# A change to a kernel

A Trainium2 kernel in raw Bass. Each change is traced through the code before it is run; then its result is given, and at the end why.

## The inputs

From the reference program:

~~~python
D_MODEL = 1024
BATCH = 1
SEQ = 512
DEPTH = 2
CHUNK = 64
N_META = 16
EPS = 1e-6
NEG_INF = -1e30
FFN_RESIDUAL = 0.5
D_FF = 2816
D_CONV = 512
CONV_WIDTH = 3
D_SSM = 512
SSM_GROUP = 16
SSM_GROUPS = D_SSM // SSM_GROUP
SSM_STATE = 64
DT_MIN = 0.001
DT_MAX = 0.1
D_IN_EVEN = 3 * D_CONV + D_SSM
D_MIX_EVEN = D_CONV + D_SSM
N_HEADS = 16
N_KV_HEADS = 4
Q_PER_KV = N_HEADS // N_KV_HEADS
HEAD_DIM = 64
D_QKV = (N_HEADS + 2 * N_KV_HEADS) * HEAD_DIM
WINDOW = 128
WINDOW_CHUNKS = WINDOW // CHUNK
N_EVEN = (DEPTH + 1) // 2
N_ODD = DEPTH // 2
kernel_name = 'hybrid_conv_s5_swa_macaron_trunk'
~~~

The reference program's inputs, by name, type and shape:

~~~text
x: float32 [1, 512, 1024]
meta_tokens: float32 [16, 1024]
norm_ff1: float32 [2, 1024]
ff1_w_gate: float32 [2, 1024, 2816]
ff1_w_up: float32 [2, 1024, 2816]
ff1_w_down: float32 [2, 2816, 1024]
norm_mix: float32 [2, 1024]
even_w_in: float32 [1, 1024, 2048]
conv_w: float32 [1, 3, 512]
ssm_lambda_re: float32 [1, 32, 64]
ssm_lambda_im: float32 [1, 32, 64]
ssm_log_step: float32 [1, 32]
ssm_b_re: float32 [1, 32, 64, 16]
ssm_b_im: float32 [1, 32, 64, 16]
ssm_c_re: float32 [1, 32, 16, 64]
ssm_c_im: float32 [1, 32, 16, 64]
ssm_d: float32 [1, 512]
glu_w: float32 [1, 512, 512]
glu_b: float32 [1, 512]
even_w_out: float32 [1, 1024, 1024]
attn_w_qkv: float32 [1, 1024, 1536]
attn_q_norm: float32 [1, 64]
attn_k_norm: float32 [1, 64]
attn_sinks: float32 [1, 16]
attn_w_o: float32 [1, 1024, 1024]
norm_ff2: float32 [2, 1024]
ff2_w_gate: float32 [2, 1024, 2816]
ff2_w_up: float32 [2, 1024, 2816]
ff2_w_down: float32 [2, 2816, 1024]
~~~

## The kernel

This version passes the check below. Parts that the changes do not touch are left out, as marked.

~~~python
import math
from contextlib import ExitStack
import concourse.bass as bass
from concourse import mybir
F32 = mybir.dt.float32
F32R = mybir.dt.float32r
I32 = mybir.dt.int32
ALU = mybir.AluOpType
ACT = mybir.ActivationFunctionType
AX_X = mybir.AxisListType.X
P = 128
ARENA = 11300
BLK = 16
UNITW = BLK * P
def trunk_program(nc, a, out, stop=None):
    SEQ, DM = a["x"].shape[1], a["x"].shape[2]
    META = a["meta_tokens"].shape[0]
    L = META + SEQ
    KD = DM // P
    DFF = a["ff1_w_gate"].shape[2]
    NF = DFF // P
    PART = [12, NF - 12]
# ... lines 23 to 29 left out
    NT = SEQ // P
    NH = a["attn_sinks"].shape[1]
    HD = a["attn_q_norm"].shape[1]
    NKV = (a["attn_w_qkv"].shape[2] // HD - NH) // 2
    QP = NH // NKV
    CH = 64
    NC = SEQ // CH
    KEYS = P + META + 1
# ... lines 38 to 44 stand in the diff
    MIX = (FU, FJ)
    GLU = (MIX[0] + 2 * KC, MIX[1] + 4 * KC)
    WOUT = (GLU[0] + 1, GLU[1] + KC)
    FF.append((WOUT[0] + KD // 2, WOUT[1] + KD))
    FF.append((FF[1][0] + FU, FF[1][1] + FJ))
    ATT = (FF[2][0] + FU, FF[2][1] + FJ)
    WO = (ATT[0] + 2 + NKV, ATT[1] + 2 * NKV)
    FF.append((WO[0] + KD // 2, WO[1] + KD))
# ... lines 53 to 58 left out
    REAL = (META, SEQ, 1)
# ... lines 60 to 62 left out
    with ExitStack() as ctx:
        def sb(name, shape, dt=F32):
            return ctx.enter_context(nc.sbuf_tensor(name, shape, dt))
        def sem(name):
            return ctx.enter_context(nc.semaphore(name))
# ... lines 68 to 70 left out
        act_h = sb("act_h", [P, PART[0], L], F32R)
        act_l = sb("act_l", [P, PART[0], L], F32R)
        raw = sb("raw", [P, 2, UNITW])
# ... lines 74 to 79 left out
        q_squares = t_bs[:].rearrange("p b n -> p (b n)")[:, 0:2 * SEQ]
# ... lines 81 to 90 left out
        ps = ctx.enter_context(nc.psum_tensor("ps", [P, 8, 512], F32))
        tabs = nc.dram_tensor("ssm_tables", (KC, P, GT * (T + 1) * H + 2 * P * GT + 3 * GT * NCH), F32, kind="Internal").ap()
        def carve(sizes):
            at, got = 0, []
            for n in sizes:
                got.append(arena[:, at:at + n])
                at += n
            assert at <= ARENA, at
# ... lines 99 to 107 left out
        assert DM <= 2 * G * H
# ... lines 109 to 113 left out
        assert 3 * WCL <= NT * DM
# ... lines 115 to 121 left out
        bl = tab[:, WCL + WP:WCL + 2 * WP].rearrange("p (g n) -> p g n", g=GT)
        krow = bl
        cos_t, sin_t, rho_t = (tab[:, WCL + 2 * WP + k * WC:WCL + 2 * WP + (k + 1) * WC] for k in range(3))
        uc4 = uc.rearrange("p (g n) -> p g n", g=GT)
        yc = uc
        u_g = u_c.rearrange("p (g c) -> p g c", g=GT)
        blt_g = blt.rearrange("p (g n) -> p g n", g=GT)
        kloc_g = kloc.rearrange("p (g n) -> p g n", g=GT)
# ... lines 130 to 136 stand in the diff
        vs = vs.rearrange("p (j n) -> p j n", j=NT)
        vm = vm.rearrange("p (g c n) -> p g c n", g=NKV, c=2)
        bias = bias.rearrange("p (b v h n) -> p b v h n", b=2, v=2, h=2)
        s_all = s_all.rearrange("p (b k n) -> p b k n", b=2, k=4)
        pn_m = pn_m.rearrange("p (b n) -> p b n", b=2)
        stat = stat.rearrange("p (b k n) -> p b k n", b=2, k=3)
# ... lines 143 to 149 stand in the diff
        x_landed, vec_landed, par_landed, sink_landed = [sem(f"x_landed{t}") for t in range(NT + 1)], sem("vec_landed"), sem("par_landed"), sem("sink_landed")
        lam_landed, gate_split = sem("lam_landed"), [sem("gate_high"), sem("gate_low")]
        tok_sq, tok_r, r_diag = sem("tok_sq"), sem("tok_r"), sem("r_diag")
        consts = sem("consts")
        init_full, init_evac = sem("init_full"), sem("init_evac")
        silu_done = [sem(f"silu_done{n}") for n in range(4)]
        gated = [sem(f"gated{n}") for n in range(4)]
        act_h_done = [sem(f"act_h_done{n}") for n in range(4)]
        act_ready = [sem(f"act_ready{n}") for n in range(4)]
        sq_done, ssq_step, xh_done, x_ready = sem("sq_done"), sem("ssq_step"), sem("xh_done"), sem("x_ready")
        ssum_full, var_ready, sd_ready, r_ready = sem("ssum_full"), sem("var_ready"), sem("sd_ready"), sem("r_ready")
        prep = sem("prep")
        piece_out, trig_out = [sem("piece_out0"), sem("piece_out1")], sem("trig_out")
        tab_landed, kloc_landed = sem("tab_landed"), [sem("kloc_zero"), sem("kloc_landed")]
        dve_mix = sem("dve_mix")
        xf, xe, yf, ye = sem("xbank_full"), sem("xbank_evac"), sem("ybank_full"), sem("ybank_evac")
        yah_done, ya_ready = sem("yah_done"), sem("ya_ready")
        z_step = sem("z_step")
        z_ready, yth_done, yt_ready = sem("z_ready"), sem("yth_done"), sem("yt_ready")
        krow_ready = sem("krow_ready")
        yb_prod, ybh_done, yb_ready = sem("yb_prod"), sem("ybh_done"), sem("yb_ready")
# ... lines 171 to 177 stand in the diff
        fin_full, fin_evac, fin_half, out_done = sem("fin_full"), sem("fin_evac"), [sem("fin_half0"), sem("fin_half1")], sem("out_done")
        block = ctx.enter_context(nc.Block())
        count = {}
        def scaled(m):
            return m + 1 if m < 4 else m
        def wait(eng, s, v):
            if not isinstance(v, int) or v > 0:
                eng.wait_ge(s, v)
        def windows(x, t):
            first, second = slice(0, CH), slice(CH, P)
            at = [(va[:, t, :], slice(0, P)), (vs[CH:P, t, :], first)]
            return at + ([(vs[0:CH, t + 1, :], second)] if t + 1 < NT else [])
        def span(col):
            c0, nh, nb = col
            return slice(c0, c0 + nb * nh)
# ... lines 193 to 197 left out
        def _(pool):
            g = nc.gpsimd
            made = [0]
            def const(ins):
                ins.then_inc(consts, 1)
# ... lines 203 to 205 left out
            const(g.affine_select(out=ident[:], in_=ident[:], compare_op=ALU.not_equal, fill=1.0, base=0,
# ... lines 207 to 213 left out
            assert made[0] == 8
            n_par = 0
            pool.wait_ge(raw_landed[0], 32)
            for half in range(2):
                rows = slice(half * ST, (half + 1) * ST)
# ... lines 219 to 222 left out
                cols = slice(half * ST, (half + 1) * ST)
# ... lines 224 to 229 left out
            assert n_par + 2 == 10
            steps = [0]
            def did(ins):
                ins.then_inc(prep, 1)
# ... lines 234 to 359 left out
            for hf in range(KC // 2):
# ... lines 361 to 392 left out
                for f2 in range(2):
                    for at, buf in ((0, cbuf), (WC, sbuf_), (2 * WC, rbuf)):
                        pool.dma_start(tabs[2 * hf + f2, :, WCL + 2 * WP + at:WCL + 2 * WP + at + WC], buf[:, f2 * WC:(f2 + 1) * WC]).then_inc(trig_out, 16)
# ... lines 396 to 398 left out
            def table(ft, x_a, row_a, x_b, row_b, lo, n, at):
# ... lines 400 to 410 left out
                tt(buf, buf, ptmp[:, 0:w], ALU.subtract)
                pool.dma_start(tabs[ft, :, at:at + w], buf).then_inc(piece_out[m % 2], 16)
# ... lines 413 to 436 left out
            did(g.memset(k_all[:, :, CH + SEQ + META:KROW], 0.0))
# ... lines 438 to 444 left out
            tt(d0[:, 0:P], d1, d0[:, 0:P], ALU.subtract)
            ts(d0[CH:P, 0:P], d0[CH:P, 0:P], 2.0 ** (-16.0 / NH), ALU.mult)
# ... lines 447 to 450 left out
            def group_bias(g_):
                b = g_ % 2
                for hh in range(2):
                    slope = -(2.0 ** (-8.0 * (QP * g_ + hh + 1) / NH))
                    ts(bias[:, b, 0, hh, 0:P + META], dist, slope, ALU.mult)
                    ts(bias[:, b, 1, hh, CH:P + META], dist[:, CH:P + META], slope, ALU.mult)
                for t in range(2):
                    rows = slice(t * CH, (t + 1) * CH)
                    for v_ in range(2):
                        did(g.tensor_copy(bias[rows, b, v_, :, KEYS - 1], sink_t[rows, QP * g_ + 2 * t:QP * g_ + 2 * t + 2]))
# ... lines 461 to 470 stand in the diff
                wait(sp, wl_ready, c - 1 + 2 * i)
                for src, b0, nk in sources:
                    m = src.shape[2]
                    sp.dma_start(raw[:, c % 2, b0 * P:b0 * P + nk * m].rearrange("p (k m) -> p k m", k=nk), src).then_inc(raw_landed[c % 2], 16)
            def by_rows(w):
                return w.rearrange("(k p) f -> p k f", p=P)
            def ffn_loads(n):
# ... lines 478 to 502 left out
            for i in range(KC):
                for s, (c0, c1) in enumerate(((3 * DC, 2 * DC), (0, DC))):
                    load_unit(MIX[0] + s, i, [(w_in[:, :, c0 + i * P:c0 + (i + 1) * P], 0, KD), (w_in[:, :, c1 + i * P:c1 + (i + 1) * P], KD, KD)])
# ... lines 506 to 516 left out
            kv = slice(NH * HD, (NH + 2 * NKV) * HD)
            for n in range(2):
                load_unit(ATT[0] + n, 0, [(w_qkv[:, 4 * n + 2 * m:4 * n + 2 * m + 2, kv], 2 * m * 4, 2) for m in range(2)])
            with sp.Fori(0, NKV // 2) as i:
# ... lines 521 to 528 left out
            for d in range(KD - 1):
                sp.wait_ge(fin_evac, d + 1)
                sp.dma_start(by_token(0, d), arena[:, d * SEQ:(d + 1) * SEQ].rearrange("p (t f) -> p t f", t=NT)).then_inc(out_done, 16)
            for hf in range(2):
                sp.wait_ge(fin_half[hf], 1)
                at = (KD - 1) * SEQ + hf * SEQ // 2
                sp.dma_start(by_token(hf * NT // 2, KD - 1)[:, 0:NT // 2, :], arena[:, at:at + SEQ // 2].rearrange("p (t f) -> p t f", t=NT // 2)).then_inc(out_done, 16)
            sp.wait_ge(out_done, 16 * (KD + 1))
        @block.tensor
        def _(pe):
            def mm3(pair, slot, blocks, x_h, x_l, k0, col, before_last=None, n_last=1):
                c0, nh, nb = col
                n = len(blocks)
                for k, b in enumerate(blocks):
                    if k == n - n_last and before_last:
                        before_last()
                    for q, (w, x) in enumerate(((wh, x_h), (wh, x_l), (wl, x_h))):
                        for hf in range(nb):
                            last = nc.tensor.matmul(ps[:, 2 * pair + hf, 0:nh], w[:, slot, b * P:(b + 1) * P],
                                                    x[:, k0 + k, c0 + hf * nh:c0 + (hf + 1) * nh],
                                                    start=(k == 0 and q == 0), stop=(k == n - 1 and q == 2))
                return last
            def token_sums(m, col):
                c0, nh, nb = col
# ... lines 553 to 556 left out
            def x_job(u, j, pair, slot, blocks, col, m=None, new_unit=True):
                if new_unit:
                    pe.wait_ge(wl_ready, u + 1)
                wait(pe, tile_evac, j - 1)
# ... lines 561 to 564 left out
                mm3(pair, slot, blocks, xh, xl, 0, col, before).then_inc(tile_full, 1)
            def output_tile(d):
                pe.wait_ge(tile_evac, FF[3][1] + FJ - KD + d + 1)
# ... lines 568 to 572 left out
            def first_job(col):
                c0, nh, nb = col
# ... lines 575 to 581 left out
                last.then_inc(tile_full, 1)
            def ffn(n, col):
                m = FFNORM[n]
                u0, j0 = FF[n]
                done = 0
                for part, nf in enumerate(PART):
                    def gate_up(i, m=None):
                        for s in range(2):
                            u, j = u0 + s + 2 * i, j0 + 2 * s + 4 * i
                            if m == 0 and s == 0:
                                first_job(col)
                                first_scale()
                                pe.wait_ge(wl_ready, 1)
# ... lines 595 to 607 left out
                    def down(i):
                        for s in range(2):
                            pe.wait_ge(wl_ready, u0 + s + 2 * i + 1)
                            pe.wait_ge(tile_evac, j0 + s + 2 * i - 1)
                            pe.wait_ge(act_ready[n], done - 1)
                            mm3(s, (u0 + s) % 2, range(nf), act_h, act_l, 0, col,
                                lambda: pe.wait_ge(act_ready[n], done)).then_inc(tile_full, 1)
# ... lines 615 to 675 left out
            def mixer(i, m=None):
# ... lines 677 to 686 left out
                pe.wait_ge(tile_evac, j + 1)
# ... lines 688 to 725 left out
            pe.wait_ge(wl_ready, GLU[0] + 1)
            for k in range(KC):
                j = GLU[1] + k
                pe.wait_ge(tile_evac, j - 1)
                pe.wait_ge(yt_ready, KC)
                mm3(k % 2, GLU[0] % 2, range(k, KC * KC, KC), act_h, act_l, 2 * KC, ALL).then_inc(tile_full, 1)
            def project(u0, j0, col, inputs):
                with pe.Fori(0, KD // 4) as i:
                    for s in range(2):
                        for n in range(2):
                            if n == 0:
                                pe.wait_ge(wl_ready, u0 + s + 2 * i + 1)
                            pe.wait_ge(tile_evac, j0 + 2 * s + n + 4 * i - 1)
                            for sm, c in inputs[0]:
                                pe.wait_ge(sm, c)
                            mm3(n, (u0 + s) % 2, range(n * KD, (n + 1) * KD), act_h, act_l, 0, col,
                                lambda: pe.wait_ge(*inputs[1]), inputs[2]).then_inc(tile_full, 1)
# ... lines 743 to 745 left out
            u0, j0 = ATT
            KVW = 2 * NKV * HD
            token_tiles = [(4, 0, META)] + [((5, 6, 7, 0)[t], META + t * P, P) for t in range(NT)]
            def key_value(n, bank, c0, width):
                slot = (u0 + n) % 2
                for k in range(n * KD // 2, (n + 1) * KD // 2):
                    if bank == 4:
                        pe.wait_ge(x_ready, KD * 4 + k + 1)
                    for q, (x, w) in enumerate(((xh, wh), (xl, wh), (xh, wl))):
                        last = nc.tensor.matmul(ps[0:width, bank, 0:KVW], x[:, k, c0:c0 + width], w[:, slot, k % 4 * KVW:(k % 4 + 1) * KVW],
# ... lines 756 to 763 left out
            pe.wait_ge(wl_ready, u0 + 1)
            for t, tile_at in enumerate(token_tiles):
# ... lines 766 to 769 left out
            pe.wait_ge(wl_ready, u0 + 2)
            for tile_at in token_tiles:
                key_value(1, *tile_at).then_inc(kv_full, 1)
            def query_part(g, t, half):
                slot = (u0 + g) % 2
                if half == 0:
                    if t == 0:
                        pe.wait_ge(wl_ready, u0 + 2 + g + 1)
# ... lines 778 to 784 stand in the diff
                    for q, (w, x) in enumerate(((wh, xh), (wh, xl), (wl, xh))):
                        last = nc.tensor.matmul(ps[:, 2 + t, :], w[:, slot, b * P:(b + 1) * P], x[:, k, c0:c0 + width],
                                                start=(k == 0 and q == 0), stop=(k == KD - 1 and q == 2))
                if half:
                    last.then_inc(tile_full, 1)
            def query_sums(g):
                pe.wait_ge(hn_sq, 2 * g + 2)
                pe.wait_ge(tile_evac, j0 + 2 * g + 2)
                for c in range(NC):
                    last = nc.tensor.matmul(ps[:, 3, 2 * c:2 * c + 2], q_squares[:, c * P:(c + 1) * P], pair_ones[:, 0:P:HD], start=True, stop=True)
                last.then_inc(hn_sum, 1)
            def keys_t():
                pe.wait_ge(key_ready, NT + 1)
                for b in range(2):
                    nc.tensor.transpose(ps[:, 1, b * META:(b + 1) * META], r[0:META, b * P:(b + 1) * P], ident[0:META, 0:META])
                    for t in range(NT):
                        at = t % 2 * 256 + b * P
                        last = nc.tensor.transpose(ps[:, 6 + b, t * P:(t + 1) * P], (t_a, t_c)[t // 2][:, at:at + P], ident[:])
                    last.then_inc(kt_full, 1)
            def scores(n):
                g, j = divmod(n, NT)
                if j == 0:
                    pe.wait_ge(qn_step, QSTEPS * (g + 1))
                    pe.wait_ge(kt_act, g // 2 + 1)
                    pe.wait_ge(kt_dve, 1 + (g + 1) // 2)
                wait(pe, s_evac, n)
                for c in range(2):
                    at = (2 * j + c) * CH
                    for hh in range(2):
                        rows = slice(hh * HD, (hh + 1) * HD)
                        q_in = q_hat[rows, g % 2, 2 * j + c, :, :].rearrange("p t n -> p (t n)")
                        o = ps[:, 4 + hh, c * KEYS:(c + 1) * KEYS]
                        nc.tensor.matmul(o[:, 0:P], q_in, k_all[rows, g, at:at + P], start=True, stop=True)
                        last = nc.tensor.matmul(o[:, P:KEYS], q_in, k_all[rows, g, CH + SEQ:CH + SEQ + META + 1], start=True, stop=True)
# ... lines 819 to 826 left out
            def values(n):
# ... lines 828 to 830 left out
                wait(pe, ol_done, n - 1)
                for c, x in enumerate((vs, va)):
# ... lines 833 to 841 left out
            query_sums(0)
# ... lines 843 to 846 left out
            scores(1)
            query_part(1, 1, 1)
            def out_part(d, k0, k1):
                c0, width, _ = REAL
                for k in range(k0, k1):
                    b = d % 2 * KD + k
                    for q, (w, x) in enumerate(((wh, act_h), (wh, act_l), (wl, act_h))):
# ... lines 854 to 876 stand in the diff
                out_part(d, KD - 2, KD).then_inc(tile_full, 1)
            for d in range(4, KD):
# ... lines 879 to 885 stand in the diff
            def split_high(c, i, jobs):
                act.wait_ge(raw_landed[c % 2], 32 * (c // 2 + 1) + 32 * i)
                wait(act, tile_full, jobs)
                nc.scalar.activation(wh[:, c % 2, :], raw[:, c % 2, :], ACT.Copy).then_inc(wh_ready, 1)
            def norm_input(m, d, col, evacuated):
                cols = span(col)
                act.wait_ge(*evacuated)
                nc.scalar.activation(sq[:, cols], h[:, d, cols], ACT.Square).then_inc(sq_done, 1)
                scaled_high(m, d, col)
            def scaled_high(m, d, col):
                cols = span(col)
                nc.scalar.activation(xh[:, d, cols], h[:, d, cols], ACT.Copy,
# ... lines 898 to 902 left out
            def output_tile(d):
                act.wait_ge(fin_full, d + 1)
                nc.scalar.activation(arena[:, d * SEQ:(d + 1) * SEQ], ps[:, 4 + d % 4, :], ACT.Copy).then_inc(fin_evac, 1)
            def ffn(n, col):
                m = FFNORM[n]
                u0, j0 = FF[n]
                cols = span(col)
                done = 0
                for part, nf in enumerate(PART):
                    def gate_up(i, first=False):
                        for s in range(2):
                            j, k = j0 + 2 * s + 4 * i, done + s + 2 * i
                            split_high(u0 + s + 1, i, j)
                            if first and s == 0 and n:
                                root_mean(m, col)
                            act.wait_ge(tile_evac, j + 1)
                            nc.scalar.activation(t_b[:, cols], t_a[:, cols], ACT.Silu).then_inc(silu_done[n], 1)
                            act.wait_ge(gated[n], k + 1)
                            nc.scalar.activation(act_h[:, s + 2 * i, cols], t_c[:, cols], ACT.Copy).then_inc(act_h_done[n], 1)
# ... lines 922 to 925 left out
                    j0 += 2 * nf
                    done += nf
                    def down(i, last=False):
                        for s in range(2):
                            if not (last and s == 1):
                                split_high(u0 + s + 1, i, j0 + s + 2 * i)
                            if part == 1 and n == 3 and 2 * i + s:
                                output_tile(2 * i + s - 1)
                            if part == 1 and n < 3:
                                norm_input(m + 1, s + 2 * i, col, (tile_evac, j0 + s + 2 * i + 1))
# ... lines 936 to 956 left out
            nc.scalar.activation(act_l[0:META, 2 * NT:2 * NT + 2, 0:512], v_meta[0:META, :].rearrange("p (b n) -> p b n", b=2), ACT.Square, accum_out=tok[0:META, 0, NT:NT + 1]).then_inc(tok_sq, 1)
            for t in range(NT):
                act.wait_ge(x_landed[t], 16)
                nc.scalar.activation(act_l[:, 2 * t:2 * t + 2, 0:512], v_xs[:, t, :].rearrange("p (b n) -> p b n", b=2), ACT.Square, accum_out=tok[:, 0, t:t + 1]).then_inc(tok_sq, 1)
            act.wait_ge(raw_landed[0], 32)
            GW = KD * P
            nc.scalar.activation(wh[:, 0, 0:GW], raw[:, 0, 0:GW], ACT.Copy).then_inc(gate_split[0], 1)
# ... lines 964 to 967 left out
            for d in range(KD):
                scaled_high(0, d, ALL)
                if d == KD // 2:
                    nc.scalar.activation(wh[:, 0, GW:2 * GW], raw[:, 0, GW:2 * GW], ACT.Copy).then_inc(wh_ready, 1)
            act.wait_ge(tok_r, 2)
            for t in range(NT):
                nc.scalar.activation(t_c[:, t * P:(t + 1) * P], ident[:], ACT.Copy, scale=tok[:, 1, t:t + 1]).then_inc(r_diag, 1)
            nc.scalar.activation(t_b[0:META, 0:META], ident[0:META, 0:META], ACT.Copy, scale=tok[0:META, 1, NT:NT + 1]).then_inc(r_diag, 1)
# ... lines 976 to 981 left out
            def y_high(i):
                act.wait_ge(ye, 4 * i + 4)
                nc.scalar.activation(act_h[:, 2 * KC + i, :], y_t, ACT.Copy).then_inc(yth_done, 1)
            def mixer(i, first):
# ... lines 986 to 992 left out
                nc.scalar.activation(uc4[0:NCH].rearrange("c g (t h) -> c t g h", t=T),
                                     X[0:NCH, :].rearrange("c (t g h) -> c t g h", t=T, g=GT), ACT.Copy).then_inc(xe, 1)
# ... lines 995 to 997 left out
                nc.scalar.activation(blt, X, ACT.Copy).then_inc(xe, 1)
                split_high(MIX[0] + 2, i, j + 2)
                act.wait_ge(dve_mix, 5 * i + 5)
                nc.scalar.activation(act_h[:, i, :], t_a[:], ACT.Copy).then_inc(yah_done, 1)
# ... lines 1002 to 1007 left out
            for k in range(KC):
                act.wait_ge(tile_full, GLU[1] + k + 1)
                nc.scalar.activation(halves(t_b, ALL), banks(2 * (k % 2), ALL), ACT.Sigmoid,
                                     bias=vec[:, V_GLUB + k:V_GLUB + k + 1]).then_inc(tile_evac, 1)
                act.wait_ge(yb_prod, k + 1)
                nc.scalar.activation(act_h[:, KC + k, :], t_a[:], ACT.Copy).then_inc(ybh_done, 1)
# ... lines 1014 to 1022 left out
            u0, j0 = ATT
# ... lines 1024 to 1027 left out
            for n, (bank, width) in enumerate(((4, META), (5, P), (6, P), (7, P), (0, P))):
                act.wait_ge(kv_full, n + 1)
                wait(act, key_sum, n - 1)
                nc.scalar.activation(t_b[0:width, n % 2 * KW:(n % 2 + 1) * KW], ps[0:width, bank, 0:KW], ACT.Square).then_inc(key_sq, 1)
                if n == 0:
                    act.wait_ge(tok_ready, 1)
                    for c in range(4):
                        rows = slice(c * 32, c * 32 + META)
                        last = nc.scalar.activation(vm[rows, :, c // 2, c % 2 * HD:(c % 2 + 1) * HD], ps[0:META, bank, KW:2 * KW].rearrange("p (g n) -> p g n", g=NKV),
                                                    ACT.Copy, scale=toks[0:META, 0, 0:1])
                else:
                    for out_v, rows in windows(None, n - 1):
                        last = nc.scalar.activation(out_v, ps[rows, bank, KW:2 * KW], ACT.Copy, scale=toks[rows, 0, n:n + 1])
                last.then_inc(value_evac, 1)
            split_high(u0 + 3, 0, 0)
            def query_tile(g, t):
                act.wait_ge(tile_full, j0 + 2 * g + t + 1)
                wait(act, hn_sum, g)
                if g == 0:
                    act.wait_ge(key_ready, NT + 1)
                by_chunk = lambda x: x.rearrange("p (c n) -> p c n", c=NC)
                nc.scalar.activation(q_squares.rearrange("p (c t n) -> p c t n", c=NC, t=2)[:, :, t, :], by_chunk(ps[:, 2 + t, :]), ACT.Square).then_inc(hn_sq, 1)
                if g >= 2:
                    act.wait_ge(s_full, NT * (g - 1))
                nc.scalar.activation(q_hat[:, g % 2, :, t, :], by_chunk(ps[:, 2 + t, :]), ACT.Copy, scale=vec[:, V_QN:V_QN + 1]).then_inc(tile_evac, 1)
            def key_tile(g):
                act.wait_ge(kt_full, g // 2 + 1)
                for half in range(2):
                    last = nc.scalar.activation(k_all[half * HD:(half + 1) * HD, g, CH:CH + SEQ], ps[0:HD, 6 + g // 2, :], ACT.Copy, scale=vec[0:HD, V_KN:V_KN + 1])
                last.then_inc(kt_act, 1)
            def exps(n):
                st = stat[:, n % 2]
                act.wait_ge(nm_ready, n + 1)
                for k in range(4):
                    p = s_all[:, n % 2, k, 0:KEYS]
                    last = nc.scalar.activation(p, p, ACT.Exp, bias=st[:, 0, k:k + 1], accum_out=st[:, 1, k:k + 1])
                last.then_inc(es_ready, 1)
            def probs(n):
                act.wait_ge(pt_full, n + 1)
                nc.scalar.activation(p_w, ps[:, 6, :], ACT.Copy).then_inc(pw_evac, 1)
            def out_high(n):
                g, j = divmod(n, NT)
                act.wait_ge(o_full, n + 1)
                nc.scalar.activation(act_h[:, 2 * g:2 * g + 2, META + j * P:META + (j + 1) * P].rearrange("p t (c n) -> p t c n", c=2),
                                     ps[:, n % 2, 0:2 * P].rearrange("p (c t n) -> p t c n", c=2, t=2), ACT.Copy).then_inc(oh_done, 1)
# ... lines 1073 to 1075 left out
            split_high(u0 + 4, 0, j0 + 2)
# ... lines 1077 to 1080 left out
            exps(1)
            for n in range(NB):
                g = n // NT
                probs(n)
                if n + 2 < NB:
                    exps(n + 2)
                if g + 2 < NKV and n % 2 == 1:
                    query_tile(g + 2, n % NT // 2)
# ... lines 1089 to 1097 stand in the diff
            last = (KD - 1) * SEQ
            nc.scalar.activation(arena[:, last + SEQ // 2:last + SEQ], ps[:, 4, SEQ // 2:SEQ], ACT.Copy).then_inc(fin_half[1], 1)
        @block.vector
        def _(dve):
            v = nc.vector
            def split_low(c, i):
                dve.wait_ge(wh_ready, c + 2 * i + 1)
                v.tensor_tensor(wl[:, c % 2, :], raw[:, c % 2, :], wh[:, c % 2, :].bitcast(F32), ALU.subtract).then_inc(wl_ready, 1)
# ... lines 1106 to 1115 left out
            def scaled_low(m, d, col):
# ... lines 1117 to 1119 left out
                v.scalar_tensor_tensor(xl[:, d, cols], h[:, d, cols], gain, xh[:, d, cols].bitcast(F32), ALU.mult, ALU.subtract).then_inc(x_ready, 1)
            def rms(m, col):
                cols = span(col)
                dve.wait_ge(ssum_full, m + 1)
                v.tensor_scalar(halves(sq, col), banks(4, col), 1.0 / DM, EPS, ALU.mult, ALU.add).then_inc(var_ready, 1)
# ... lines 1125 to 1127 left out
            def residual(d, j, pair, scale, m, col):
                dve.wait_ge(tile_full, j + 1)
                hd = halves(h[:, d, :], col)
                v.scalar_tensor_tensor(hd, tile(pair, col), scale, hd, ALU.mult, ALU.add).then_inc(tile_evac, 1)
                if m is not None:
                    norm_input(m, d, col)
            def ffn(n, col):
                m = FFNORM[n]
                u0, j0 = FF[n]
                cols = span(col)
                done = 0
                for part, nf in enumerate(PART):
                    def gate_up(i, first=False):
                        for s in range(2):
                            j, k = j0 + 2 * s + 4 * i, done + s + 2 * i
                            split_low(u0 + s + 1, i)
                            if first and s == 0:
                                rms(m, col) if n else first_scale()
                            dve.wait_ge(tile_full, j + 1)
                            v.tensor_tensor(halves(t_a, col), tile(0, col), halves(r, col), ALU.mult).then_inc(tile_evac, 1)
                            dve.wait_ge(tile_full, j + 2)
                            wait(dve, act_ready[n], k)
                            v.tensor_tensor(halves(t_c, col), tile(1, col), halves(r, col), ALU.mult).then_inc(tile_evac, 1)
                            dve.wait_ge(tile_evac, j + 2)
# ... lines 1152 to 1154 left out
                            v.tensor_tensor(act_l[:, s + 2 * i, cols], t_c[:, cols], act_h[:, s + 2 * i, cols].bitcast(F32), ALU.subtract).then_inc(act_ready[n], 1)
# ... lines 1156 to 1189 left out
            v.tensor_scalar(tok[0:META, 0, NT:NT + 1], tok[0:META, 0, NT:NT + 1], 1.0 / DM, EPS, ALU.mult, ALU.add).then_inc(var_ready, 1)
# ... lines 1191 to 1194 left out
            v.tensor_tensor(wl[:, 0, 0:GW], raw[:, 0, 0:GW], wh[:, 0, 0:GW].bitcast(F32), ALU.subtract).then_inc(gate_split[1], 1)
# ... lines 1196 to 1200 left out
            dve.wait_ge(wh_ready, 1)
            v.tensor_tensor(wl[:, 0, GW:2 * GW], raw[:, 0, GW:2 * GW], wh[:, 0, GW:2 * GW].bitcast(F32), ALU.subtract).then_inc(wl_ready, 1)
# ... lines 1203 to 1216 left out
            def step_mix(ins, n):
                ins.then_inc(dve_mix, 1)
# ... lines 1219 to 1236 left out
            def y_low(i):
# ... lines 1238 to 1242 left out
                v.tensor_tensor(act_l[:, 2 * KC + i, :], y_t, act_h[:, 2 * KC + i, :].bitcast(F32), ALU.subtract).then_inc(yt_ready, 1)
            def mixer(i, first):
# ... lines 1245 to 1252 left out
                dve.wait_ge(tile_full, j + 1)
                v.tensor_tensor(halves(u_t, ALL), tile(0, ALL), halves(r, ALL), ALU.mult).then_inc(tile_evac, 1)
                dve.wait_ge(tile_full, j + 2)
                v.tensor_tensor(halves(t_b, ALL), tile(1, ALL), halves(r, ALL), ALU.mult).then_inc(tile_evac, 1)
                if not first:
                    y_low(i - 1)
                dve.wait_ge(tile_full, j + 3)
                v.tensor_tensor(halves(t_a, ALL), tile(0, ALL), halves(r, ALL), ALU.mult).then_inc(tile_evac, 1)
                dve.wait_ge(tile_evac, j + 3)
# ... lines 1262 to 1269 left out
                split_low(MIX[0] + 2, i)
                dve.wait_ge(tile_full, j + 4)
                v.tensor_tensor(halves(t_a, ALL), tile(1, ALL), halves(r, ALL), ALU.mult).then_inc(tile_evac, 1)
                dve.wait_ge(tile_evac, j + 4)
                v.tensor_tensor(t_a[:], t_a[:], t_c[:], ALU.mult).then_inc(dve_mix, 1)
                dve.wait_ge(yah_done, i + 1)
                v.tensor_tensor(act_l[:, i, :], t_a[:], act_h[:, i, :].bitcast(F32), ALU.subtract).then_inc(ya_ready, 1)
# ... lines 1277 to 1285 left out
            split_low(WOUT[0], 0)
            for k in range(KC):
                wait(dve, yb_prod, k)
                v.tensor_tensor(t_c[:], act_h[:, 2 * KC + k, :].bitcast(F32), act_l[:, 2 * KC + k, :].bitcast(F32), ALU.add).then_inc(dve_mix, 1)
                dve.wait_ge(dve_mix, 5 * KC + k + 1)
                dve.wait_ge(tile_evac, GLU[1] + k + 1)
                v.tensor_tensor(t_a[:], t_b[:], t_c[:], ALU.mult).then_inc(yb_prod, 1)
                dve.wait_ge(ybh_done, k + 1)
                v.tensor_tensor(act_l[:, KC + k, :], t_a[:], act_h[:, KC + k, :].bitcast(F32), ALU.subtract).then_inc(yb_ready, 1)
            def project(u0, j0, col, m):
                clear_sums(m)
                with dve.Fori(0, KD // 4) as i:
                    for s in range(2):
                        split_low(u0 + s + 1, i)
                        for n in range(2):
                            residual(2 * s + n + 4 * i, j0 + 2 * s + n + 4 * i, n, 1.0, m, col)
# ... lines 1302 to 1304 left out
            u0, j0 = ATT
            def stepper(sm):
                made = [0]
                def step(ins):
                    ins.then_inc(sm, 1)
                    made[0] += 1
                    dve.wait_ge(sm, made[0])
                return step, made
            def inverse_root(step, y, w, var):
                step(v.tensor_scalar(y.bitcast(I32), var.bitcast(I32), -0.5, 1597463007.0, ALU.mult, ALU.add))
                for _ in range(3):
                    step(v.tensor_tensor(w, y, y, ALU.mult))
                    step(v.scalar_tensor_tensor(w, w, -0.5, var, ALU.mult, ALU.mult))
# ... lines 1318 to 1324 stand in the diff
            def token_norms():
                tstep(v.memset(tok_var, 1.0))
                dve.wait_ge(ssum_full, 5)
                tstep(v.tensor_scalar(tok_var[0:META, 0:1], ps[0:META, 1, 0:1], 1.0 / DM, EPS, ALU.mult, ALU.add))
                tstep(v.tensor_scalar(tok_var[:, 1:NTT], ps[:, 1, 1:NTT], 1.0 / DM, EPS, ALU.mult, ALU.add))
                inverse_root(tstep, r_tok[:, 0:NTT], tok_w[:, 0:NTT], tok_var[:, 0:NTT])
                for c in range(2):
                    for t in range(2):
                        last = v.tensor_copy(r_chunk[t * CH:(t + 1) * CH, c:NC:2], r_tok[c * CH:(c + 1) * CH, 1:NTT])
                tstep(last)
                v.scalar_tensor_tensor(r2_chunk, r_chunk, 1.0 / HD, r_chunk, ALU.mult, ALU.mult)
                v.scalar_tensor_tensor(r2_tok[:, 0:NTT], r_tok[:, 0:NTT], 1.0 / HD, r_tok[:, 0:NTT], ALU.mult, ALU.mult).then_inc(tok_ready, 1)
                dve.wait_ge(tok_ready, 1)
            def key_sums(n):
                dve.wait_ge(key_sq, n + 1)
                width = P if n else META
                v.tensor_reduce(ssk[0:width, NKV * n:NKV * (n + 1)], t_b[0:width, n % 2 * 256:(n % 2 + 1) * 256].rearrange("p (g n) -> p g n", g=NKV),
                                AX_X, ALU.add).then_inc(key_sum, 1)
            def key_norms(n0, n1):
                dve.wait_ge(key_sum, n1)
                by_tile = lambda x: x[:, NKV * n0:NKV * n1].rearrange("p (t g) -> p t g", g=NKV)
                of_tok = lambda x: x[:, n0:n1].unsqueeze(2).to_broadcast([P, n1 - n0, NKV])
                key(v.tensor_tensor(by_tile(ssk), by_tile(ssk), of_tok(r2_tok), ALU.mult))
                flat = lambda x: x[:, NKV * n0:NKV * n1]
                key(v.tensor_scalar(flat(ssk), flat(ssk), EPS, None, ALU.add))
                inverse_root(key, flat(ky), flat(kw), flat(ssk))
                key(v.tensor_tensor(by_tile(ky), by_tile(ky), of_tok(r_tok), ALU.mult))
                for n in range(n0, n1):
                    dve.wait_ge(value_evac, n + 1)
                    width = P if n else META
                    bank = (4, 5, 6, 7, 0)[n]
                    dst = (t_a, t_c)[(n - 1) // 2][:, (n - 1) % 2 * 256:((n - 1) % 2 + 1) * 256] if n else r[0:META, 0:256]
                    by_head = lambda x: x.rearrange("p (g n) -> p g n", g=NKV)
                    v.tensor_tensor(by_head(dst), by_head(ps[0:width, bank, 0:256]),
                                    ky[0:width, NKV * n:NKV * (n + 1)].unsqueeze(2).to_broadcast([width, NKV, HD]), ALU.mult).then_inc(key_ready, 1)
            def key_tile(g):
# ... lines 1361 to 1378 stand in the diff
                if j == 0 and g >= 2:
                    dve.wait_ge(prep, count[f'bias{g}'])
                dve.wait_ge(s_full, n + 1)
                for c in range(2):
                    for hh in range(2):
                        col = 2 * (2 * j + c) + hh
                        last = v.scalar_tensor_tensor(s_all[:, n % 2, 2 * c + hh, 0:KEYS], ps[:, 4 + hh, c * KEYS:(c + 1) * KEYS], rq[:, g % 2, col:col + 1],
                                                      bias[:, g % 2, 1 if j == 0 and c == 0 else 0, hh, :], ALU.mult, ALU.add)
                last.then_inc(s_evac, 1)
                dve.wait_ge(s_evac, n + 1)
                v.tensor_reduce(st[:, 0, 0:4], s_all[:, n % 2, :, 0:KEYS], AX_X, ALU.max, negate=True).then_inc(nm_ready, 1)
            def normed(n):
# ... lines 1391 to 1397 left out
                of_den = lambda w: st[:, 2, 0:4].unsqueeze(2).to_broadcast([P, 4, w])
                v.tensor_tensor(by_tile((t_a, t_c)[n % 2][:, 0:4 * P]), p[:, :, 0:P], of_den(P), ALU.mult)
                v.tensor_tensor(by_tile(pn_m[:, n % 2, :])[:, :, 0:META + 1], p[:, :, P:KEYS], of_den(META + 1), ALU.mult).then_inc(pn_ready, 1)
# ... lines 1401 to 1403 left out
            def out_low(n):
# ... lines 1405 to 1407 left out
                v.tensor_tensor(cols(act_l), ps[:, n % 2, 0:2 * P].rearrange("p (c t n) -> p t c n", c=2, t=2),
                                cols(act_h).bitcast(F32), ALU.subtract).then_inc(ol_done, 1)
            dve.wait_ge(prep, count["att_consts"])
            split_low(u0 + 1, 0)
            tstep(v.memset(keyn[:, 0, 0:NKV], 1.0))
            token_norms()
            split_low(u0 + 2, 0)
# ... lines 1415 to 1418 left out
                key_sums(n)
            key_norms(3, 5)
            split_low(u0 + 3, 0)
            dve.wait_ge(kt_full, 2)
            for b in range(2):
                src = slice(b * HD, (b + 1) * HD)
                for half in range(2):
# ... lines 1426 to 1432 stand in the diff
            key_tile(3)
            normed(0)
            softmax(1)
            for n in range(NB):
                g, j = divmod(n, NT)
# ... lines 1438 to 1454 stand in the diff
                norm_input(5, d, REAL)
            ffn(3, REAL)
            dve.wait_ge(fin_full, KD)
            last = (KD - 1) * SEQ
            v.tensor_copy(arena[:, last:last + SEQ // 2], ps[:, 4 + (KD - 1) % 4, 0:SEQ // 2]).then_inc(fin_half[0], 1)
_INS = ['x', 'meta_tokens', 'norm_ff1', 'ff1_w_gate', 'ff1_w_up', 'ff1_w_down', 'norm_mix', 'even_w_in', 'conv_w',
        'ssm_lambda_re', 'ssm_lambda_im', 'ssm_log_step', 'ssm_b_re', 'ssm_b_im', 'ssm_c_re', 'ssm_c_im', 'ssm_d',
# ... lines 1462 to 1478 left out
~~~

## The check

Each version is built for the chip and then run in the instruction-level simulator with its race detector on. The run must end, and the outputs must be finite and agree with the reference within bounds. A version can fail by a data race, a semaphore race, a deadlock, NaN or inf, wrong values, a read of memory that it has not written, or a refusal by the build. The simulator fills memory that was never written with NaN and refuses most reads of bytes that still belong to an earlier tile.

## Change 1, to the kernel above

~~~diff
--- before.py
+++ after.py
@@ -38,7 +38,7 @@
     KROW = CH + SEQ + META + 8
     NB = NT * NKV
     EPS = 1e-6
-    QSTEPS = 13
+    QSTEPS = 15
     assert ST * 2 == P and T * H == P and NCH * T == L and NH * HD == DM and META % 16 == 0
     FU, FJ = NF + 2 * KD, 2 * NF + 2 * KD
     FF = [(0, 0)]
@@ -130,7 +130,7 @@
         z_g = z.rearrange("p (g c) -> p g c", g=GT)
         zs_g = zs.rearrange("p (g c) -> p g c", g=GT)
         (q_hat, k_all, va, vs, vm, bias, s_all, pn_m, p_w, p_m, stat, toks, keyn, rq, nq, sink_t, dist) = carve(
-            [2 * 2 * SEQ, NKV * KROW, NT * 256, NT * 256, NKV * 2 * P, 2 * 2 * 2 * KEYS, 2 * 4 * KEYS, 2 * P, 512, P, 2 * 3 * 4, 6 * 8, 3 * 20, 2 * 16, 2 * 16, NH, P + META])
+            [2 * 2 * SEQ, NKV * KROW, NT * 256, NT * 256, NKV * 2 * P, 2 * 2 * 2 * KEYS, 2 * 4 * KEYS, 2 * P, 512, P, 2 * 3 * 4, 6 * 8, 3 * 20, 2 * 16, 3 * 16, NH, P + META])
         q_hat = q_hat.rearrange("p (b c t n) -> p b c t n", b=2, c=NC, t=2)
         k_all = k_all.rearrange("p (g n) -> p g n", g=NKV)
         va = va.rearrange("p (j n) -> p j n", j=NT)
@@ -143,7 +143,8 @@
         toks = toks.rearrange("p (k n) -> p k n", k=6)
         keyn = keyn.rearrange("p (k n) -> p k n", k=3)
         rq = rq.rearrange("p (b n) -> p b n", b=2)
-        nq = nq.rearrange("p (b n) -> p b n", b=2)
+        nq = nq.rearrange("p (b n) -> p b n", b=3)
+        w3h, w3l = act_h[:, NT * 2:NT * 3, 0:512], act_l[:, NT * 2:NT * 3, 0:512]
         raw_landed = [sem("raw_landed0"), sem("raw_landed1")]
         wh_ready, wl_ready = sem("wh_ready"), sem("wl_ready")
         tile_full, tile_evac = sem("tile_full"), sem("tile_evac")
@@ -171,7 +172,7 @@
         kv_half, kv_full, key_sq, key_sum, value_evac = sem("kv_half"), sem("kv_full"), sem("key_sq"), sem("key_sum"), sem("value_evac")
         tok_step, tok_ready, key_step, key_ready = sem("tok_step"), sem("tok_ready"), sem("key_step"), sem("key_ready")
         kt_full, kt_act, kt_dve = sem("kt_full"), sem("kt_act"), sem("kt_dve")
-        hn_sq, hn_sum, qn_step = sem("hn_sq"), sem("hn_sum"), sem("qn_step")
+        hn_sq, hn_sum, hn_var, qn_step = sem("hn_sq"), sem("hn_sum"), sem("hn_var"), sem("qn_step")
         s_full, s_evac, nm_ready, es_ready, rd_ready, pn_ready = sem("s_full"), sem("s_evac"), sem("nm_ready"), sem("es_ready"), sem("rd_ready"), sem("pn_ready")
         pt_full, pw_evac, pm_evac, o_full = sem("pt_full"), sem("pw_evac"), sem("pm_evac"), sem("o_full")
         oh_done, ol_done = sem("oh_done"), sem("ol_done")
@@ -461,10 +462,33 @@
             group_bias(0)
             group_bias(1)
             count['att_consts'] = steps[0]
+            qn = [0]
+            def qstep(ins):
+                ins.then_inc(qn_step, 1)
+                qn[0] += 1
+                pool.wait_ge(qn_step, qn[0])
+            def query_norm(g_):
+                var, w, y = nq[:, g_ % 2, :], nq[:, 2, :], rq[:, g_ % 2, :]
+                pool.wait_ge(hn_var, g_ + 1)
+                if g_ >= 2:
+                    pool.wait_ge(s_evac, NT * (g_ - 1))
+                qstep(g.tensor_scalar(var, var, EPS, None, ALU.add))
+                qstep(g.tensor_scalar(y.bitcast(I32), var.bitcast(I32), -0.5, 1597463007.0, ALU.mult, ALU.add))
+                for _ in range(3):
+                    qstep(g.tensor_tensor(w, y, y, ALU.mult))
+                    qstep(g.tensor_tensor(w, w, var, ALU.mult))
+                    qstep(g.tensor_scalar(w, w, -0.5, 1.5, ALU.mult, ALU.add))
+                    qstep(g.tensor_tensor(y, y, w, ALU.mult))
+                by_chunk = y.rearrange("p (c h) -> p c h", h=2)
+                qstep(g.tensor_tensor(by_chunk, by_chunk, toks[:, 1, 0:NC].unsqueeze(2).to_broadcast([P, NC, 2]), ALU.mult))
+                assert qn[0] == QSTEPS * (g_ + 1)
+            query_norm(0)
+            query_norm(1)
             for g_ in range(2, NKV):
                 pool.wait_ge(s_evac, NT * (g_ - 1))
                 group_bias(g_)
                 count[f'bias{g_}'] = steps[0]
+                query_norm(g_)
         @block.sync
         def _(sp):
             def load_unit(c, i, sources):
@@ -778,7 +802,7 @@
                     if g:
                         pe.wait_ge(tile_evac, j0 + 2 * g + t - 1)
                         if t == 1:
-                            pe.wait_ge(qn_step, QSTEPS * (g - 1) + 1)
+                            pe.wait_ge(hn_var, g)
                 c0, width, _ = REAL
                 for k in range(half * KD // 2, (half + 1) * KD // 2):
                     b = t * KD + k
@@ -854,23 +878,27 @@
                         last = nc.tensor.matmul(ps[:, 2 + d, :], w[:, (WO[0] + d // 2) % 2, b * P:(b + 1) * P], x[:, k, c0:c0 + width],
                                                 start=(k == 0 and q == 0), stop=(k == KD - 1 and q == 2))
                 return last
+            fill = {8: (0, 0, 2), 9: (0, 2, 4), 10: (1, 0, 2), 11: (1, 2, 4), 12: (0, 4, 6), 13: (1, 4, 6), 14: (2, 0, 6), 15: (3, 0, 6)}
             for n in range(NB):
                 probs_t(n)
-                if n % NT == 0 and 1 + n // NT < NKV:
-                    query_sums(1 + n // NT)
                 if n + 2 < NB:
                     scores(n + 2)
                 if 2 + n // NT < NKV:
                     query_part(2 + n // NT, n % NT // 2, n % 2)
-                if n >= NB - NT:
-                    d = n - (NB - NT)
-                    pe.wait_ge(wl_ready, WO[0] + d // 2 + 1)
-                    pe.wait_ge(ol_done, NB - NT)
-                    pe.wait_ge(tile_evac, WO[1])
-                    if d >= 2:
-                        pe.wait_ge(s_evac, NB)
-                    out_part(d, 0, KD - 2)
+                if n in fill:
+                    d, k0, k1 = fill[n]
+                    if k0 == 0:
+                        pe.wait_ge(wl_ready, WO[0] + d // 2 + 1)
+                        if d < 2:
+                            pe.wait_ge(tile_evac, j0 + 2 * NKV)
+                            pe.wait_ge(hn_var, NKV)
+                        else:
+                            pe.wait_ge(s_evac, NB)
+                    pe.wait_ge(ol_done, n // NT * NT)
+                    out_part(d, k0, k1)
                 values(n)
+                if n % NT == 0 and 1 + n // NT < NKV:
+                    query_sums(1 + n // NT)
             for d in range(4):
                 if d == 0:
                     pe.wait_ge(ol_done, NB)
@@ -879,7 +907,16 @@
                 if d % 2 == 0:
                     pe.wait_ge(wl_ready, WO[0] + d // 2 + 1)
                 pe.wait_ge(tile_evac, WO[1] + d - 1)
-                mm3(d % 2, (WO[0] + d // 2) % 2, range(d % 2 * KD, (d % 2 + 1) * KD), act_h, act_l, 0, REAL).then_inc(tile_full, 1)
+                if d < 6:
+                    c0, width, _ = REAL
+                    for k in range(KD):
+                        b = d % 2 * KD + k
+                        at = slice(b % 4 * P, (b % 4 + 1) * P)
+                        for q, (w, x) in enumerate(((w3h, act_h), (w3h, act_l), (w3l, act_h))):
+                            last = nc.tensor.matmul(ps[:, 2 * (d % 2), :], w[:, b // 4, at], x[:, k, c0:c0 + width], start=(k == 0 and q == 0), stop=(k == KD - 1 and q == 2))
+                    last.then_inc(tile_full, 1)
+                else:
+                    mm3(d % 2, (WO[0] + d // 2) % 2, range(d % 2 * KD, (d % 2 + 1) * KD), act_h, act_l, 0, REAL).then_inc(tile_full, 1)
             ffn(3, REAL)
         @block.scalar
         def _(act):
@@ -1089,9 +1126,13 @@
                 out_high(n)
                 if n % NT == 0 and g + 2 <= NKV:
                     split_high(u0 + 4 + (g + 1) % 2, (g + 1) // 2, j0 + 2 * (g + 2))
+                if n == NB - NT:
+                    c = WO[0] + 2
+                    act.wait_ge(raw_landed[c % 2], 32 * (c // 2 + 1))
+                    nc.scalar.activation(w3h, raw[:, c % 2, :].rearrange("p (t n) -> p t n", t=NT), ACT.Copy).then_inc(wh_ready, 1)
             for d in range(KD):
-                if d % 2 == 0 and d:
-                    split_high(WO[0] + d // 2 + 1, 0, WO[1] + d)
+                if d in (2, 6):
+                    split_high(WO[0] + d // 2 + (2 if d == 2 else 1), 0, WO[1] + d)
                 norm_input(5, d, REAL, (tile_evac, WO[1] + d + 1))
             ffn(3, REAL)
             act.wait_ge(fin_full, KD)
@@ -1318,7 +1359,6 @@
                     step(v.scalar_tensor_tensor(y, w, 1.5, y, ALU.add, ALU.mult))
             tstep, _ = stepper(tok_step)
             key, _ = stepper(key_step)
-            qstep, qn = stepper(qn_step)
             r_tok, r_chunk, r2_tok, r2_chunk, tok_var, tok_w = (toks[:, k, :] for k in range(6))
             ssk, ky, kw = (keyn[:, k, :] for k in range(3))
             NTT = NT + 1
@@ -1361,18 +1401,12 @@
                 for half in range(2):
                     last = v.tensor_scalar(k_all[half * HD:(half + 1) * HD, g, CH:CH + SEQ], ps[HD:P, 6 + g // 2, :], vec[HD:P, V_KN:V_KN + 1], None, ALU.mult)
                 last.then_inc(kt_dve, 1)
-            def query_norm(g):
+            def query_var(g):
                 dve.wait_ge(hn_sum, g + 1)
-                var, y, w = nq[:, 0, :], rq[:, g % 2, :], nq[:, 1, :]
+                if g >= 2:
+                    dve.wait_ge(qn_step, QSTEPS * (g - 1))
                 by_chunk = lambda x: x.rearrange("p (c h) -> p c h", h=2)
-                of_chunk = lambda x: x[:, 0:NC].unsqueeze(2).to_broadcast([P, NC, 2])
-                if g >= 2:
-                    dve.wait_ge(s_evac, NT * (g - 1))
-                qstep(v.tensor_tensor(by_chunk(var), by_chunk(ps[:, 3, 0:2 * NC]), of_chunk(r2_chunk), ALU.mult))
-                qstep(v.tensor_scalar(var, var, EPS, None, ALU.add))
-                inverse_root(qstep, y, w, var)
-                qstep(v.tensor_tensor(by_chunk(y), by_chunk(y), of_chunk(r_chunk), ALU.mult))
-                assert qn[0] == QSTEPS * (g + 1)
+                v.tensor_tensor(by_chunk(nq[:, g % 2, :]), by_chunk(ps[:, 3, 0:2 * NC]), r2_chunk[:, 0:NC].unsqueeze(2).to_broadcast([P, NC, 2]), ALU.mult).then_inc(hn_var, 1)
             def softmax(n):
                 g, j = divmod(n, NT)
                 st = stat[:, n % 2]
@@ -1426,7 +1460,7 @@
                     last = v.tensor_scalar(k_all[half * HD:(half + 1) * HD, b:NKV:2, CH + SEQ:CH + SEQ + META], ps[src, 1, 0:2 * META].rearrange("p (g n) -> p g n", g=2),
                                            vec[src, V_KN:V_KN + 1], None, ALU.mult)
             last.then_inc(kt_dve, 1)
-            query_norm(0)
+            query_var(0)
             key_tile(1)
             softmax(0)
             split_low(u0 + 4, 0)
@@ -1438,17 +1472,21 @@
                 probs_meta(n)
                 if n + 1 < NB:
                     normed(n + 1)
-                if j == 0 and g + 1 < NKV:
-                    query_norm(g + 1)
+                if j == 1 and g + 1 < NKV:
+                    query_var(g + 1)
                 if n + 2 < NB:
                     softmax(n + 2)
                 out_low(n)
                 if j == 2 and g + 2 <= NKV:
                     split_low(u0 + 4 + (g + 1) % 2, (g + 1) // 2)
+                if n == NB - NT:
+                    c = WO[0] + 2
+                    dve.wait_ge(wh_ready, c + 1)
+                    v.tensor_tensor(w3l, raw[:, c % 2, :].rearrange("p (t n) -> p t n", t=NT), w3h.bitcast(F32), ALU.subtract).then_inc(wl_ready, 1)
             clear_sums(5)
             for d in range(KD):
-                if d % 2 == 0 and d:
-                    split_low(WO[0] + d // 2 + 1, 0)
+                if d in (2, 6):
+                    split_low(WO[0] + d // 2 + (2 if d == 2 else 1), 0)
                 dve.wait_ge(tile_full, WO[1] + d + 1)
                 hd = h[:, d, META:L]
                 v.tensor_tensor(hd, ps[:, 2 + d if d < 4 else 2 * (d % 2), :], hd, ALU.add).then_inc(tile_evac, 1)
~~~

### Trace

1. Hunks in order.
- `QSTEPS` goes from 13 to 15.
- `nq` grows from 2*16 to 3*16 columns of the arena.
- New views `w3h, w3l` cover slots 8..11 of `act_h` and `act_l`, columns 0:512.
- New semaphore `hn_var`.
- Pool gains `query_norm`, which increments `qn_step` and uses `nq` and `rq`.
- PE `query_part` at t == 1 now waits on `hn_var`.
- PE main loop: a `fill` table for `out_part` over n = 8..15 with new waits, and `query_sums` moves after `values(n)`.
- PE tail: d = 4, 5 read `w3h/w3l`.
- ACT and DVE split unit WO[0]+2 into `w3h/w3l` at n = 12, and the tail splits happen at d in (2, 6).
- DVE `query_norm` becomes `query_var`, moved from j == 0 to j == 1.

2. Constants. SEQ = 512 gives NT = 4 and NC = 8. NKV = 4 gives NB = 16. META = 16, KEYS = 145 and KROW = 600. The new norm has 2 + 3*4 + 1 = 15 steps, so `assert qn[0] == QSTEPS * (g_ + 1)` holds.

3. Arena, in columns: 2048 + 2400 + 1024 + 1024 + 1024 + 1160 + 1160 + 256 + 512 + 128 + 24 + 48 + 60 + 32 + 48 + 16 + 144 = 11108. This is under ARENA = 11300, so the carve assert holds. The margin is 192 columns, or 768 bytes.

4. Are Pool's operands legal? They are `nq`, `rq` and `toks`, all in SBUF. The only PSUM read, `ps[:, 3, 0:2 * NC]`, stays on DVE in `query_var`. The Trainium skill's GPSIMD page says Pool has no PSUM access, and also that consecutive Pool instructions are not a barrier between Q7 cores. Every `qstep` waits on `qn_step` for its own completion.

5. Who orders the bytes of the norm? `query_var(g)` writes `nq[:, g % 2]` and increments `hn_var`; Pool waits `hn_var >= g_+1` first. The overwrite of `nq[:, 0]` by g = 2 waits `qn_step >= 15`, which is the end of norm 0. Pool reads `toks[:, 1]`, which is `r_chunk`; it was written under `tstep` before `query_var(0)` in DVE order, with a completion wait. `softmax` reads `rq` after `s_full`, which PE raises in `scores` after `pe.wait_ge(qn_step, QSTEPS * (g + 1))`. The reuse of `rq[:, 0]` by g_ = 2 waits `s_evac >= 4`, covering softmax 0..3. This path is ordered.

6. First trips of the PE loop. n = 0: `query_part(2, 0, 0)`, `values(0)`, then `query_sums(1)`. DVE at n = 1 runs `query_var(1)` with `hn_sum >= 2`, giving `hn_var` = 2. PE at n = 2 runs `scores(4)`, needing `qn_step >= 30`; Pool's `query_norm(1)` follows `hn_var` 2. `query_part(2, 1, 0)` waits `hn_var >= 2`, so bank 3 has been read before it is overwritten. No cycle here.

7. Middle trip. PE at n = 4 issues `query_sums(2)` after `values(4)`. DVE at n = 5 runs `query_var(2)`, giving `hn_var` = 3. `scores(8)` at PE n = 6 needs `qn_step >= 45`, which Pool reaches after `hn_var` 3 and `s_evac` 4. At the same trip `query_part(3, 1, 0)` waits `hn_var >= 3`. Both are met.

8. PE at n = 8. `8 in fill` yields (0, 0, 2), so k0 == 0 and d = 0 < 2. Its waits are:
- `wl_ready >= WO[0] + 1` = u0+7. DVE's `split_low` at j == 2, g = 1 (n = 6) handles unit u0+6. Met.
- `tile_evac >= j0 + 8`. ACT's `query_tile(3, 1)` at n = 7 supplies it. Met.
- `pe.wait_ge(hn_var, NKV)`, that is `hn_var >= 4`.

Which instruction supplies the fourth increment? The semaphore is new, and its only increment is in `query_var`. The calls are g = 0 before the loop, then g+1 at j == 1: n = 1, 5 and 9 for g = 1, 2 and 3. The fourth is `query_var(3)`, which begins with `dve.wait_ge(hn_sum, 4)`.

9. Who raises `hn_sum` to 4? `query_sums(0)` runs before the loop. In the loop, `if n % NT == 0 and 1 + n // NT < NKV` gives `query_sums(1)` at n = 0, (2) at n = 4 and (3) at n = 8. Each ends in one `last.then_inc(hn_sum, 1)`. The n = 8 call stands after `values(n)`, hence after the fill block's wait in PE's program order. At that wait `hn_sum` is 3 and `hn_var` is at most 3.

10. Could another path break the cycle? PE waits for DVE's `query_var(3)`, and DVE waits for a matmul that sits behind PE's own wait. DVE also needs `values(8)` for `out_low(8)` before n = 9, and that too is behind the wait. The fill branch is static Python, so every schedule meets it. The old placement issued `query_sums` before `scores`, ahead of any output-part wait. This is a certain deadlock.

11. Remaining places. Do `w3h/w3l` slots 8..11 collide with attention output? `out_high` writes slots 2g..2g+1, at most 7. `raw` of 2048 columns as (4, 512) matches the view. The split at n = 12 raises `wh_ready` and `wl_ready` to WO[0]+3, after unit WO[0]+1 at n = 8 and n = 10. Consistent.

12. Tail split. At d == 2 ACT calls `split_high(WO[0] + 3, 0, WO[1] + 2)`, writing slot (WO[0]+3)%2, which is also the slot of unit WO[0]+1. PE reads that unit for d = 2 and 3 in `out_part(d, KD - 2, KD)`, and finishes those at `tile_full` WO[1]+3 and +4. The wait is only for WO[1]+2, so the write into `wh` is not ordered after those reads. `split_low` on `wl` follows `wh_ready` only. This is a second fault, a data race, but execution would have to pass n = 8 to reach it.

13. Ranking. The cycle at PE n = 8 is certain and comes first; the weight-slot race lies behind it. The forecast is that the run stops with PE waiting on `hn_var >= 4` and DVE and Pool starved behind it.

Verdict before the run: it deadlocks (chance of passing: 2 in 100).

### Result

The version deadlocked.

~~~text
DeadlockException: Deadlock detected!
simulate(): machine quiescent with 9 timeline(s) still parked — deadlock:
  Core 0: DVE waits for ACT, ACT waits for PE, PE waits for DVE.
  The program has branches, so an instruction said to be still to come may never run.
  Core 0: DVE is stuck at I-11461 (TensorTensor, kernel.py:1442): oh_done (Sem195) is 8 and must be >= 9. ACT I-9510 (Activation, kernel.py:1108) would add 1, but ACT is stuck at it; 7 more instructions would add to it.
  Core 0: ACT is stuck at I-9510 (Activation, kernel.py:1108): o_full (Sem194) is 8 and must be >= 9. PE I-7158 (Matmult, kernel.py:860) would add 1, but comes 13 instructions after I-7143, where PE is stuck; 7 more instructions would add to it.
  Core 0: PE is stuck at I-7143 (EventSemaphore, just before kernel.py:878): hn_var (Sem183) is 3 and must be >= 4. DVE I-11472 (TensorTensor, kernel.py:1409) would add 1, but comes 7 instructions after I-11461, where DVE is stuck.
  Core 0: PL is stuck at I-1140 (EventSemaphore, just before kernel.py:475): hn_var (Sem183) is 3 and must be >= 4. DVE I-11472 (TensorTensor, kernel.py:1409) would add 1, but comes 7 instructions after I-11461, where DVE is stuck.
  Core 0: SP is stuck at I-11999 (FusedRegOps, just before kernel.py:498): wl_ready (Sem103) is 134 and must be >= 135. DVE I-11501 (TensorTensor, kernel.py:1146
~~~

## Trying a fix

Steps 8 to 10 found it: PE's `hn_var` is 3 of 4, and DVE I-11472 waits behind `oh_done` 8 of 9, ACT behind `o_full` 8 of 9. Only `d == 1` writes bank 3, so only it needs that wait. Step 12's weight-slot race is mended too. SP's line is cut.

~~~diff
--- before.py
+++ after.py
@@ -892,5 +892,6 @@
                         if d < 2:
                             pe.wait_ge(tile_evac, j0 + 2 * NKV)
-                            pe.wait_ge(hn_var, NKV)
+                            if d == 1:
+                                pe.wait_ge(hn_var, NKV)
                         else:
                             pe.wait_ge(s_evac, NB)
@@ -1133,5 +1134,5 @@
             for d in range(KD):
                 if d in (2, 6):
-                    split_high(WO[0] + d // 2 + (2 if d == 2 else 1), 0, WO[1] + d)
+                    split_high(WO[0] + d // 2 + (2 if d == 2 else 1), 0, WO[1] + (4 if d == 2 else d))
                 norm_input(5, d, REAL, (tile_evac, WO[1] + d + 1))
             ffn(3, REAL)
~~~

At n = 8 PE fills bank 2, guarded by `tile_evac`, then reaches `values(8)` and `query_sums(3)`. DVE raises `hn_var` to 4 at n = 9, before bank 3 is filled at n = 10. The tail split now waits for `tile_full` WO[1]+4; PE's first four tail tiles have no wait on ACT's tail, so no cycle appears. The remaining risk is Pool's untried arithmetic and a left-out user of slots 8 to 11. Chance of passing: 83 in 100.

The patched version passed the check.

The run confirms that the `hn_var` ring is gone; the patched version was not run on a chip. The patch cures the fault. "only it needs that wait" is false: at n = 10 `scores(12)` already waits for `qn_step` 60, which Pool reaches after the fourth `hn_var`, so `d == 1` does not need it either. The `tile_full` edit was not tested alone; it gives up the early split of WO[0]+3 and holds ACT and DVE at d = 2 meanwhile. No further place to mend shows.

## Why change 1 failed

The deciding rule comes from the code: an engine's own program order puts its wait ahead of the work that would satisfy it. Before the change the output parts began at n = 12, behind `scores(12)` and its `qn_step` wait, and `query_sums` stood ahead of them, so bank 3 was safe without a wait of its own.

A chip would hang too; the Trainium skill's page on debugging hangs lists unsatisfiable semaphore waits as a cause.

The trace in hindsight. The forecast was right, and steps 8 to 10 decided it. Step 10 gives both paths; the message shows DVE parked on the second, `out_low(8)`, so it had not yet reached the `hn_sum` wait.

Step 12 is false in one detail: "`split_low` on `wl` follows `wh_ready` only". DVE had also passed `tile_full` >= WO[1]+2 at d = 1, which still falls short of the +3 and +4 needed.

That step's second fault stands in the failing code, but no run reached it. The patched version does not have it: unit WO[0]+3 is still split at d = 2, but only after `tile_full` reaches WO[1]+4.

To carry over. When a wait is added or moved earlier, or a producer is moved later, find for each wait concerned the instruction that makes its last needed increment, and check that nothing this instruction depends on, its own engine's earlier work included, sits behind the wait on the waiting engine. Check too which bank the wait protects, since here d = 0 did not touch it.
